# A change to a kernel

A Trainium2 kernel in raw Bass. Each change is traced through the code before it is run; then its result is given, and at the end why.

## The inputs

From the reference program:

~~~python
D_MODEL = 1024
BATCH = 1
SEQ = 256
DEPTH = 2
CHUNK = 64
N_MIXERS = 3
ALPHA = (2.0 * DEPTH) ** 0.25
BETA = (8.0 * DEPTH) ** -0.25
LN_EPS = 1e-5
RMS_EPS = 1e-6
SC_WIDTH = 3
MLA_HEADS = 8
QK_NOPE = 128
QK_ROPE = 64
V_HEAD = 128
Q_LORA = 3 * D_MODEL // 8
KV_LORA = D_MODEL // 4
ROPE_THETA = 10000.0
Q_BLOCK = 128
CONF_WIDTH = 31
D_FF = 4 * D_MODEL
N_A = len(range(0, DEPTH, N_MIXERS))
N_B = len(range(1, DEPTH, N_MIXERS))
N_C = len(range(2, DEPTH, N_MIXERS))
N_A_LAYERS = DEPTH // 2
N_B_LAYERS = DEPTH - N_A_LAYERS
EPS = 1e-6
D_RNN = D_MODEL
RG_HEADS = 4
RG_BLOCK = D_RNN // RG_HEADS
CONV_W = 4
RG_C = 8.0
HEAD_DIM = 128
N_HEADS = D_MODEL // HEAD_DIM
D_ATT = N_HEADS * HEAD_DIM
MOBA_BLOCK = 256
MOBA_TOPK = 3
Q_CHUNK = 16
NEG_INF = -1e30
_drawn_inputs = setup_inputs
def setup_inputs(seed=0):
    out = dict(first_inputs(seed))
    for name, value in second_inputs(seed + 1).items():
        if name != "x":
            out[name + "_2"] = value
    return out
def setup_inputs(seed=0):
    import zlib
    import numpy as np
    out = dict(_drawn_inputs(seed))
    spreads = {}
    factors = {'mla_g_q': 8.0,
     'mla_g_kv': 8.0,
     'mla_w_uk': 2.856,
     'norm_g_2': 8.0,
     'rg_conv_b_2': 7.553,
     'rg_b_a_2': 8.0,
     'rg_b_x_2': 8.0,
     'kv_norm_g_2': 8.0,
     'kv_mod_b_2': 8.0,
     'final_norm_g_2': 2.82}
    for name, (base, spread) in spreads.items():
        noise = np.random.default_rng([zlib.crc32(name.encode()), seed]).standard_normal(out[name].shape)
        drawn = base * np.exp(spread * noise) if base else spread * noise
        out[name] = jnp.asarray(drawn.astype(out[name].dtype))
    for name, factor in factors.items():
        out[name] = (out[name] * factor).astype(out[name].dtype)
    return out
~~~

## The kernel

This version passes the check below. Parts that the changes do not touch are left out, as marked.

~~~python
from contextlib import ExitStack
import concourse.bass as bass
import numpy as np
from concourse import mybir
F32 = mybir.dt.float32
F32R = mybir.dt.float32r
ALU = mybir.AluOpType
ACT = mybir.ActivationFunctionType
AXX = mybir.AxisListType.X
P = 128
SEQ, D, D_FF = 256, 1024, 4096
TB = SEQ // P
KT = D // P
HEADS = 8
NOPE, ROPE = 128, 64
Q_LORA, KV_LORA = 384, 256
QT, CT = Q_LORA // P, KV_LORA // P
RG_C = 8.0
ALPHA = 4.0 ** 0.25
LN_EPS, RMS_EPS = 1e-5, 1e-6
NEG_INF = -1e30
GT = 2
FFG = D_FF // (GT * P)
MXG = D // (GT * P)
SCMODS = 2
NMOD = 2 * FFG
PIECE = 2048
RAW = 3
RING = 6
# ... lines 30 to 32 left out
HRING = 3
FILL = 3
GROUPS = {"sc": MXG, "ff0": FFG, "mla": MXG, "ff1": FFG, "rg": MXG, "mo": MXG}
TAIL = {"sc": 3, "ff0": 3, "mla": MXG, "ff1": 3, "rg": 1, "mo": MXG}
def piece_table():
    t = []
    def add(phase, kind, n, cols=PIECE):
        t.append(((phase, kind, n), cols))
    for g in range(MXG):
        for kind in "ChB":
# ... lines 43 to 47 left out
    def ff(phase):
        for g in range(FFG):
            if g >= FILL:
                add(phase, "down", g - FILL)
            add(phase, "up", g)
        for g in range(FFG - FILL, FFG):
            add(phase, "down", g)
# ... lines 55 to 64 stand in the diff
        add("mla", "down", g)
    ff("ff1")
    for g in range(MXG + 1):
        if g < MXG:
# ... lines 69 to 76 left out
    for kind in ("v", "k", "qg"):
# ... lines 78 to 83 left out
PIECES = piece_table()
COLS = [c for _, c in PIECES]
PI = {key: n for n, (key, _) in enumerate(PIECES)}
# ... lines 87 to 89 left out
    return phase in ("ff0", "ff1") and (kind == "up" and g >= 2 or kind == "down" and g == FFG - 1)
def stream_table():
    t, m = [], 0
    for n, (key, _) in enumerate(PIECES):
# ... lines 94 to 100 left out
WIDTH = [COLS[n] if kind == "w" else PIECE for kind, n in STREAM]
def unit_table():
    t = []
    def attention(phase, projections):
# ... lines 105 to 110 stand in the diff
                t.extend((phase, kind, h) for kind in ("PT", "O") for h in (GT * g - 2, GT * g - 1))
# ... lines 112 to 120 stand in the diff
        if g < MXG:
            t.append(("rg", "u", g))
        if g == 0:
            t.extend([("gate", 0, 0), ("gate", 0, 1)])
# ... lines 125 to 137 left out
    for phase, groups in GROUPS.items():
        t.extend((phase, g, b) for g in range(groups - TAIL[phase]) for b in range(TB))
        t.extend((phase, g, b) for b in range(TB) for g in range(groups - TAIL[phase], groups))
    return t
DN = {key: n for n, key in enumerate(down_table())}
def last_unit(phase, kind, n):
    if kind == "up":
# ... lines 145 to 155 stand in the diff
    "hidden_high": HIDDEN,
    "hidden_low": {p: n - FILL * (p in ("ff0", "ff1")) for p, n in HIDDEN.items()},
    "token_hidden": {"ff0": FILL, "ff1": FILL},
    "turned": {"ff0": FILL, "ff1": FILL},
# ... lines 160 to 176 left out
def nth(signal, phase, i=0):
    count = 0
    if signal == "rstd_ready":
        phase, i = {"ln3": ("ln3", 2 * i), "rs1": ("ln3", 2 * i + 1)}.get(phase, (phase, i))
    for p, n in SIGNALS[signal].items():
        if p == phase:
            return count + i + 1
        count += n
    raise KeyError((signal, phase))
# ... lines 186 to 195 left out
def build(nc, weights, x_in, cols_in, consts_in, rows_in, out):
    with ExitStack() as ctx:
        def sb(name, shape, dt=F32):
            return ctx.enter_context(nc.sbuf_tensor(name, shape, dt))
        raw = sb("raw", [P, RAW, PIECE])
        w_high = sb("w_high", [P, RING, PIECE], F32R)
        w_low = sb("w_low", [P, RING, PIECE], F32R)
        x = sb("x", [P, TB, D])
        z = sb("z", [P, TB, D])
        xT_h = sb("xT_h", [P, KT, SEQ], F32R)
        xT_l = sb("xT_l", [P, KT, SEQ], F32R)
        stage = sb("stage", [P, 2, 512])
        rows = sb("rows", [P, 2, D])
        consts = sb("consts", [P, 2 * P + 2 * SEQ])
# ... lines 210 to 212 left out
        macc = sb("macc", [P, 2, SEQ])
        buf_a = sb("buf_a", [P, 2, 512])
        buf_b = sb("buf_b", [P, 2, 512])
        hT_h = sb("hT_h", [P, HRING * GT, SEQ], F32R)
        hT_l = sb("hT_l", [P, HRING * GT, SEQ], F32R)
        kT = sb("kT", [P, KT, SEQ])
        area = sb("area", [P, KT, SEQ])
        small = sb("small", [P, 85])
        ident, tri = consts[:, 0:P], consts[:, P:2 * P]
# ... lines 222 to 224 left out
        stats = small[:, 0:48].rearrange("p (b n) -> p b n", b=2 * TB)
        mv = small[:, 48:56].rearrange("p (b n) -> p b n", b=2 * TB)
        ve = small[:, 56:60]
        rstd = small[:, 60:64]
        minus_half = small[:, 79:81]
        msq = small[:, 81:85]
# ... lines 231 to 236 left out
        def col(name, n=0):
            return cols[:, COL[name] + n:COL[name] + n + 1]
# ... lines 239 to 244 left out
        Y = [[ctx.enter_context(nc.psum_tensor(f"Y{b}{h}", [P, 512], F32)) for h in range(2)] for b in range(TB)]
        bank = [ctx.enter_context(nc.psum_tensor(f"bank{n}", [P, 512], F32)) for n in range(PBANKS)]
# ... lines 247 to 252 left out
        def tok(b):
            return slice(b * P, (b + 1) * P)
        def sem(name):
            return ctx.enter_context(nc.semaphore(name))
        raw_in = [sem(f"raw_in{n}") for n in range(RAW)]
        half_high, half_low = sem("half_high"), sem("half_low")
        w_high_ready = sem("w_high_ready")
        raw_done = sem("raw_done")
        product = sem("product")
        transposed = sem("transposed")
        summed = sem("summed")
        evacuated = [sem(f"evacuated{n}") for n in range(PBANKS)]
        latent = sem("latent")
        mod_added, mod_summed, mod_read = sem("mod_added"), sem("mod_summed"), sem("mod_read")
        S = {name: sem(name) for name in SIGNALS}
# ... lines 268 to 277 stand in the diff
        gated_ready, scan_ready = sem("gated_ready"), sem("scan_ready")
        dve_chain, pool_chain = sem("dve_chain"), sem("pool_chain")
        out_ready, out_done = sem("out_ready"), sem("out_done")
        def bank_of(*key):
            return bank[UN[key] % PBANKS]
        def await_product(eng, *key):
            eng.wait_ge(product, UN[key] + 1)
        def await_evacuated(eng, *key):
            eng.wait_ge(evacuated[UN[key] % PBANKS], UN[key] // PBANKS + 1)
        def evacuates(*key):
            return evacuated[UN[key] % PBANKS]
        def await_transposed(eng, *key):
            eng.wait_ge(transposed, TR[key] + 1)
        def await_piece_used(eng, n):
# ... lines 292 to 294 left out
            elif kind in ("dq", "dkv"):
                eng.wait_ge(latent, 2 * TB - 1 if kind == "dkv" else 2 * TB)
            else:
                eng.wait_ge(product, UN[last_unit(phase, kind, i)] + 1)
        def hslot(phase, g):
            if phase == "rg":
                return GT * (g % 2) if g < MXG - 1 else 2 * GT
            return GT * (g % HRING)
        def head_tiles(phase, h):
            if phase == "mo" and h < GT * HRING:
# ... lines 305 to 310 stand in the diff
        def o_gate(h):
            return q_all[:, 2 * GT + h % (2 * GT), :]
        block = ctx.enter_context(nc.Block())
        @block.sync
        def _(sp):
            def load_row(slot, which, semaphore):
                sp.dma_start(rows[:, slot, :], rows_in[which, :].partition_broadcast(P)).then_inc(semaphore, 16)
            sp.dma_start(ident, consts_in[:, 0:P]).then_inc(ident_in_done, 16)
            for b in range(TB):
                sp.dma_start(x[:, b, :], x_in[b * P:(b + 1) * P, :]).then_inc(x_in_done[b], 16)
            start = 0
            for s, (kind, n) in enumerate(STREAM):
                if s >= RAW:
                    sp.wait_ge(raw_done, s - RAW + 1)
                src = weights[start:start + P * WIDTH[s]].rearrange("(p n) -> p n", p=P)
                sp.dma_start(raw[:, s % RAW, 0:WIDTH[s]], src).then_inc(raw_in[s % RAW], 16)
                start += P * WIDTH[s]
# ... lines 328 to 336 stand in the diff
                    if which == 2:
                        sp.wait_ge(S["scores"], nth("scores", "mla", TB * HEADS - 1))
                    load_row(0, 2 * which, gain_in)
                    load_row(1, 2 * which + 1, shift_in)
            await_evacuated(sp, "mo", "O", HEADS - 1)
            load_row(1, 8, shift_in)
            for b in range(TB):
                sp.wait_ge(out_ready, b + 1)
                sp.dma_start(out[b * P:(b + 1) * P, :], x[:, b, :]).then_inc(out_done, 16)
            sp.wait_ge(out_done, 16 * TB)
        @block.tensor
        def _(pe):
            mm = nc.tensor.matmul
            issued = [0, 0]
            def open_unit(*key):
                u = UN[key]
                if u >= PBANKS:
                    pe.wait_ge(evacuated[u % PBANKS], u // PBANKS)
                return bank[u % PBANKS]
            def in_order(*key):
                assert UN[key] == issued[0], (key, UNITS[issued[0]])
                issued[0] += 1
            def await_piece(n):
                pe.wait_ge(raw_done, AT["w", n] + 1)
            def await_xT(phase, b, q):
                pe.wait_ge(S["xT_low"], nth("xT_low", phase, 2 * b + q))
            def up_tile(dst, n, tile, kts, xh, xl, fresh=None):
                for kt in range(kts):
                    if fresh and kt % 4 == 0:
                        for b in range(TB):
                            await_xT(fresh, b, kt // 4)
                    c = (tile * kts + kt) * P
                    high, low = w_high[:, n % RING, c:c + P], w_low[:, n % RING, c:c + P]
# ... lines 370 to 373 left out
            def up(n, key, tile0=0, kts=KT, xh=xT_h, xl=xT_l, fresh=None):
                dst = open_unit(*key)
                if n:
                    await_piece(n)
                else:
                    pe.wait_ge(half_low, 1)
                up_tile(dst[:, 0:SEQ], n, tile0, kts, xh, xl, fresh)
                if n == 0:
# ... lines 382 to 400 stand in the diff
                high, low = (w[:, n % RING, :].rearrange("p (t k c) -> p t k c", t=GT, k=KT) for w in (w_high, w_low))
                for kt in range(KT):
                    if kt % 4 == 0:
                        await_xT(fresh, b, kt // 4)
# ... lines 405 to 408 left out
            def turn(phase, g):
                pe.wait_ge(S["token_hidden"], nth("token_hidden", phase, g))
# ... lines 411 to 415 left out
            def token_major(dst, n, kts, width, c0, stride, b, xh, xl, first, final, fresh=None):
                for kt in range(kts):
                    if fresh and kt % 4 == 0:
                        await_xT(fresh, b, kt // 4)
                    c = kt * stride + c0
                    high, low = w_high[:, n % RING, c:c + width], w_low[:, n % RING, c:c + width]
                    mm(dst, xh[:, kt, tok(b)], high, start=first and kt == 0, stop=False)
                    mm(dst, xh[:, kt, tok(b)], low, start=False, stop=False)
                    last = mm(dst, xl[:, kt, tok(b)], high, start=False, stop=final and kt == kts - 1)
                return last
            def across(n, key, kts, width, c0=0, stride=None, xh=xT_h, xl=xT_l, blocks=range(TB)):
                dst = open_unit(*key)
# ... lines 428 to 432 left out
            def down(phase, g, b, th=hT_h, tl=hT_l):
# ... lines 434 to 436 left out
                if th is hT_h:
                    t0 = hslot(phase, g)
# ... lines 439 to 466 left out
            def transposes(name, src, signal=None, blocks=range(TB)):
                for b in blocks:
                    if signal == "z_ready":
                        pe.wait_ge(S[signal], nth(signal, name, b))
                    for q in range(2):
                        if signal == "x_ready":
                            pe.wait_ge(S[signal], nth(signal, name, 2 * b + q))
                        for i in range(4):
                            kt = 4 * q + i
                            last = nc.tensor.transpose(Y[b][q][:, i * P:(i + 1) * P], src[:, b, kt * P:(kt + 1) * P], ident)
                        last.then_inc(transposed, 1)
# ... lines 478 to 521 left out
            def values(phase, heads):
                v = z if phase == "mla" else area_v
                for h in heads:
                    dst = open_unit(phase, "PT", h)
# ... lines 526 to 532 left out
                for h in heads:
                    dst = open_unit(phase, "O", h)
# ... lines 535 to 555 left out
            for g in range(MXG):
# ... lines 557 to 559 left out
                for kind in "ChB":
                    up(PI["sc", kind, g], ("sc", kind, g), fresh="init" if (kind, g) == ("C", 0) else None)
                if 0 < g <= MXG - TAIL["sc"]:
                    for b in range(TB):
# ... lines 564 to 621 stand in the diff
            tail("mla", xT_h, xT_l, lambda: transposes("ln2", x, "x_ready", [0]))
            feed_forward("ff1", SCMODS + FFG - 1, "ln2")
            transposes("rs1", z, "z_ready")
# ... lines 625 to 640 left out
            def moba_values(b, n):
                dst = open_unit("mo", "v", b, n)
# ... lines 643 to 670 left out
        def _(pool):
            chain = [0]
            def link(instruction):
                chain[0] += 1
                instruction.then_inc(pool_chain, 1)
                pool.wait_ge(pool_chain, chain[0])
# ... lines 677 to 686 left out
            def root(n, src, epsilon, scale=1.0):
                link(nc.gpsimd.tensor_scalar(ve[:, n], src, scale, epsilon, ALU.mult, ALU.add))
                nc.gpsimd.tensor_tensor(rstd[:, n], ve[:, n], minus_half[:, 0:n.stop - n.start], ALU.pow)\
                    .then_inc(S["rstd_ready"], 1)
# ... lines 691 to 695 left out
            def diagonals(layer):
                dst = area_f if layer == 0 else z[:, 0, :]
                for n in range(2):
                    for i in range(4):
                        t = 4 * n + i
                        last = nc.gpsimd.tensor_scalar(dst[:, t * P:(t + 1) * P], ident, mcol(f"gate{layer}", t), None, ALU.mult)
                    last.then_inc(diag_ready, 1)
            pool.wait_ge(ident_in_done, 16)
            add_accumulators(range(SCMODS))
# ... lines 705 to 713 stand in the diff
            pool.wait_ge(mod_read, NMOD)
            diagonals(0)
            roots("rs2")
            await_transposed(pool, "rs2", TB - 1, 1)
# ... lines 718 to 720 left out
        def _(act):
            done = [0]
            def split_ahead(key, ahead=AHEAD):
                while done[0] < len(PIECES) and done[0] <= PI[key] + ahead:
                    n = done[0]
                    s = AT["w", n]
                    act.wait_ge(raw_in[s % RAW], 16 * (s // RAW + 1))
                    if n >= RING:
                        await_piece_used(act, n - RING)
                    start = 0
                    if n == 0:
                        start = PIECE // 2
                        nc.scalar.copy(w_high[:, 0, 0:start], raw[:, 0, 0:start]).then_inc(half_high, 1)
                    nc.scalar.copy(w_high[:, n % RING, start:COLS[n]], raw[:, s % RAW, start:COLS[n]]).then_inc(w_high_ready, 1)
                    done[0] += 1
            def hidden_high_of(phase, g):
# ... lines 737 to 741 left out
                t0 = hslot(phase, g)
                src = buf_b[:, g % 2, :].rearrange("p (t s) -> p t s", t=GT)
                nc.scalar.copy(hT_h[:, t0:t0 + GT, :], src).then_inc(hidden_high, 1)
            def turned_high(phase, g):
                act.wait_ge(S["turned"], nth("turned", phase, g))
                src = bank_of(phase, g)[:, :].rearrange("p (t s) -> p t s", t=GT)
                nc.scalar.copy(hT_h[:, hslot(phase, g):hslot(phase, g) + GT, :], src).then_inc(hidden_high, 1)
            def norm_transposed(name, blocks=range(TB)):
                for b in blocks:
                    for q in range(2):
                        await_transposed(act, name, b, q)
                        src = Y[b][q][:, :].rearrange("p (t s) -> p t s", t=4)
# ... lines 754 to 791 left out
            def exponentials(phase, h):
                for b in range(TB):
                    keys, c = (b + 1) * P, TB * (h % 2) + b
# ... lines 795 to 813 left out
            nc.scalar.activation(cth[:, :], colrange("c"), ACT.Tanh, scale=0.5).then_inc(c_tanh, 1)
            act.wait_ge(lam_exp_in, 1)
            nc.scalar.activation(prm[:, 7, :], prm[:, 6, :], ACT.Exp, scale=-1.0).then_inc(lam_exp, 1)
            for g in range(MXG):
                split_ahead(("sc", "C", g))
                await_product(act, "sc", "C", g)
                if g >= 2:
                    await_evacuated(act, "sc", "h", g - 2)
                nc.scalar.copy(kT_f[:, (g % 2) * 512:(g % 2 + 1) * 512], bank_of("sc", "C", g)[:, :])\
                    .then_inc(evacuates("sc", "C", g), 1)
                split_ahead(("sc", "h", g))
                split_ahead(("sc", "B", g))
                await_evacuated(act, "sc", "B", g)
                hidden_high_of("sc", g)
            split_ahead(("sc", "down", MXG - 1), FILL)
# ... lines 829 to 860 stand in the diff
                    for h in heads:
                        exponentials("mla", h)
                if g < MXG:
# ... lines 864 to 869 stand in the diff
            split_ahead(("mla", "down", MXG - 1), FILL)
            norm_transposed("ln2")
            feed_forward("ff1")
            split_ahead(("ff1", "down", FFG - 1), 2)
# ... lines 874 to 880 left out
            for g in range(MXG + 1):
                i = g - 1
                if g < MXG:
                    await_product(act, "rg", "u", g)
# ... lines 885 to 897 left out
                else:
# ... lines 899 to 902 left out
                    def gate_tanhs(n, kind, half_bias):
                        await_product(act, "rg", kind, i)
                        for t in range(GT):
                            kt = GT * i + t
                            last = nc.scalar.activation(area_f[:, n * 512 + t * SEQ:n * 512 + (t + 1) * SEQ],
                                                        bank_of("rg", kind, i)[:, t * SEQ:(t + 1) * SEQ], ACT.Tanh,
                                                        scale=0.5, bias=half_bias[:, kt:kt + 1])
# ... lines 910 to 981 left out
        def _(dve):
# ... lines 983 to 985 left out
            def link(instruction):
                chain[0] += 1
                instruction.then_inc(dve_chain, 1)
                dve.wait_ge(dve_chain, chain[0])
            def f32(ap):
                return ap.bitcast(F32)
            def split_ahead(key, ahead=AHEAD):
                stop = AT["w", min(PI[key] + ahead, len(PIECES) - 1)]
                while done[0] <= stop:
                    s = done[0]
                    kind, n = STREAM[s]
                    slot = raw[:, s % RAW, :]
                    if kind == "w":
                        start = 0
                        if n == 0:
                            start = PIECE // 2
                            dve.wait_ge(half_high, 1)
                            tt(w_low[:, 0, 0:start], slot[:, 0:start], f32(w_high[:, 0, 0:start]), ALU.subtract).then_inc(half_low, 1)
                        dve.wait_ge(w_high_ready, n + 1)
                        tt(w_low[:, n % RING, start:COLS[n]], slot[:, start:COLS[n]], f32(w_high[:, n % RING, start:COLS[n]]),
                           ALU.subtract).then_inc(raw_done, 1)
                    else:
                        dve.wait_ge(raw_in[s % RAW], 16 * (s // RAW + 1))
                        if n >= 2:
                            dve.wait_ge(mod_summed, n - 1)
                        accumulators = mod_acc(n)
                        first = chain[0]
                        for kt in range(KT):
                            acc, part = accumulators[:, kt % 2, :], slot[:, kt * SEQ:(kt + 1) * SEQ]
                            if kt < 2:
                                step = ts(acc, part, cs[:, kt:kt + 1], None, ALU.mult)
                            else:
                                dve.wait_ge(dve_chain, first + kt - 1)
                                step = stt(out=acc, in0=part, scalar=cs[:, kt:kt + 1], in1=acc, op0=ALU.mult, op1=ALU.add)
                            if kt < KT - 1:
                                step.then_inc(dve_chain, 1)
                                chain[0] += 1
                        step.then_inc(raw_done, 1)
                    done[0] += 1
# ... lines 1025 to 1036 left out
            def await_rstd(name, b):
                dve.wait_ge(S["rstd_ready"], nth("rstd_ready", name, b))
# ... lines 1039 to 1098 left out
            def layer_norms(name, phase, before, between, after, m=None, lows=True):
                last_piece = (phase, "down", GROUPS[phase] - 1)
                split_ahead(last_piece, before)
                layer_norm_sums(name, phase, 0)
                layer_norm_apply(name, 0)
                if m is not None:
                    read_mod(m)
                if m == NMOD - 1:
                    modulation_parameters()
                split_ahead(last_piece, between)
                if lows:
# ... lines 1110 to 1116 stand in the diff
                for g in range(FFG):
                    split_ahead((phase, "up", g), AHEAD if g else AHEAD - 1)
                    if g >= 2:
                        read_mod(m0 + g - 2)
                    dve.wait_ge(relu, nth("relu", phase, g))
                    if 2 <= g < FILL + 2:
                        dve.wait_ge(S["turned"], nth("turned", phase, g - 2))
                    squared = stt(out=buf_b[:, g % 2, :], in0=bank_of(phase, g)[:, :], scalar=0.0, in1=buf_a[:, g % 2, :],
                                  op0=ALU.max, op1=ALU.mult)
                    squared.then_inc(S["token_hidden"] if g < FILL else evacuates(phase, g), 1)
# ... lines 1127 to 1130 left out
            def softmax(phase, heads):
                for h in heads:
                    for b in range(TB):
                        keys, c = (b + 1) * P, TB * (h % 2) + b
# ... lines 1135 to 1189 left out
            for g in range(MXG):
# ... lines 1191 to 1193 left out
                tt(ch[:, :, 2:], bank_of("sc", "h", g)[:, :].rearrange("p (t s) -> p t s", t=GT),
                   kT_f[:, (g % 2) * 512:(g % 2 + 1) * 512].rearrange("p (t s) -> p t s", t=GT), ALU.mult)\
                    .then_inc(evacuates("sc", "h", g), 1)
                split_ahead(("sc", "h", g))
                await_evacuated(dve, "sc", "h", g)
# ... lines 1199 to 1207 left out
                if g == MXG - 1:
                    read_mod(0)
                await_product(dve, "sc", "B", g)
                tt(buf_b[:, g % 2, :], bank_of("sc", "B", g)[:, :], area_f[:, 1024:1536], ALU.mult).then_inc(evacuates("sc", "B", g), 1)
# ... lines 1212 to 1277 stand in the diff
            layer_norms("ln2", "mla", 2, FILL, FILL)
            feed_forward("ff1", SCMODS + FFG - 1)
            layer_norms("ln3", "ff1", 0, 2, 2, NMOD - 1, lows=False)
            for b in range(TB):
# ... lines 1282 to 1286 left out
            for g in range(MXG + 1):
                if g < MXG:
                    uc = kT[:, 2 * (g % 2):2 * (g % 2) + 2, :]
                    await_evacuated(dve, "rg", "u", g)
# ... lines 1291 to 1342 left out
            for g in range(MXG + 1):
# ... lines 1344 to 1346 left out
                if g < MXG:
# ... lines 1348 to 1350 left out
                    t0 = 2 * GT + GT * (g % 2)
# ... lines 1352 to 1364 left out
def tiles(w, kts, width=P):
    k, n = w.shape
    return w.reshape(kts, P, n // width, width).transpose(1, 2, 0, 3).reshape(P, -1)
def k_major(w, kts):
    return w.reshape(kts, P, w.shape[1]).transpose(1, 0, 2).reshape(P, -1)
def piece_of(i, phase, kind, g):
    sl = slice(g * GT * P, (g + 1) * GT * P)
    if kind == "down":
        w = {"sc": i["sc_w_out"][0], "ff0": i["ff_w2"][0], "mla": i["mla_w_o"][0], "ff1": i["ff_w2"][1],
             "rg": i["rg_w_out_2"][0], "mo": i["att_w_out_2"][0]}[phase]
        return k_major(w[sl, :], GT)
    if phase == "sc":
        return tiles(i["sc_w_in"][0][:, "BCh".index(kind) * D:][:, sl], KT)
    if kind == "up":
# ... lines 1379 to 1391 stand in the diff
            return k_major(i["mla_w_uv"][0].reshape(KV_LORA, HEADS * P), CT)
        uq = i["mla_w_uq"][0].reshape(Q_LORA, HEADS, NOPE + ROPE)
        heads = (GT * g, GT * g + 1)
        (a, b), (c, d) = [(uq[:, h, NOPE:NOPE + ROPE // 2], uq[:, h, NOPE + ROPE // 2:]) for h in heads]
# ... lines 1396 to 1404 left out
    for kind, n in STREAM:
# ... lines 1406 to 1422 left out
    return np.ascontiguousarray(np.concatenate([of[name] for name in COL_WIDTHS], axis=1))
def constants():
    r = np.arange(P)
    tri = np.where(r[None, :] > r[:, None], np.float32(NEG_INF), np.float32(0))
    freq = np.float32(10000.0) ** (-np.arange(0, ROPE, 2, dtype=np.float32) / np.float32(ROPE))
# ... lines 1428 to 1434 stand in the diff
    i = {name: np.asarray(a) for name, a in inputs.items()}
    rows = np.stack([i["ln_mix_g"][0], i["ln_mix_b"][0], i["ln_ff_g"][0], i["ln_ff_b"][0],
                     i["ln_mix_g"][1], i["ln_mix_b"][1], i["ln_ff_g"][1], i["ln_ff_b"][1], i["final_norm_g_2"]])
    arrays = {"weights": pack_weights(i), "x_in": np.ascontiguousarray(i["x"][0]), "cols_in": pack_cols(i),
# ... lines 1439 to 1445 left out
~~~

## The check

Each version is built for the chip and then run in the instruction-level simulator with its race detector on. The run must end, and the outputs must be finite and agree with the reference within bounds. A version can fail by a data race, a semaphore race, a deadlock, NaN or inf, wrong values, a read of memory that it has not written, or a refusal by the build. The simulator fills memory that was never written with NaN and refuses most reads of bytes that still belong to an earlier tile.

## Change 1, to the kernel above

~~~diff
--- before.py
+++ after.py
@@ -55,10 +55,9 @@
     ff("ff0")
     add("mla", "dkv", 0)
     for n in range(2):
-        add("mla", "dq", n, KT // 2 * Q_LORA)
-    add("mla", "kpe", 0)
+        add("mla", "dq", n, KT // 2 * (Q_LORA + ROPE))
+    add("mla", "uv", 0)
     add("mla", "uk", 0)
-    add("mla", "uv", 0)
     for g in range(MXG):
         add("mla", "q", g, 2 * GT * QT * P)
     for g in range(MXG):
@@ -105,6 +104,8 @@
         for g in range(MXG + 1):
             if g < MXG:
                 t.extend((phase, kind, g) for kind in projections)
+            if phase == "mla" and g == 0:
+                t.extend([("mla", "v", 1, 0), ("mla", "v", 1, 1)])
             if phase == "mo" and g == MXG:
                 t.extend([("gate", 1, 0), ("gate", 1, 1)])
             if g:
@@ -112,9 +113,8 @@
     for g in range(MXG):
         t.extend(("sc", kind, g) for kind in "ChB")
     t.extend(("ff0", g) for g in range(FFG))
-    t.extend([("mla", "tkv"), ("mla", "kpe"), ("mla", "k", 0), ("mla", "k", 1)])
-    t.extend([("mla", "tq", 0), ("mla", "tq", 1), ("mla", "k", 2), ("mla", "k", 3)])
-    t.extend(("mla", "v", b, n) for b in range(TB) for n in range(2))
+    t.extend([("mla", "tkv", 0), ("mla", "tq", 0), ("mla", "tkv", 1), ("mla", "v", 0, 0), ("mla", "v", 0, 1)])
+    t.extend([("mla", "k", 0), ("mla", "k", 1), ("mla", "tq", 1), ("mla", "kpe"), ("mla", "k", 2), ("mla", "k", 3)])
     attention("mla", ("qn", "qp"))
     t.extend(("ff1", g) for g in range(FFG))
     for g in range(MXG + 1):
@@ -145,11 +145,11 @@
         return (phase, n)
     if phase == "mla" and kind == "q":
         return ("mla", "qp", n)
-    return {"kpe": ("mla", "kpe"), "uk": ("mla", "k", 3), "uv": ("mla", "v", 1, 1),
+    return {"uk": ("mla", "k", 3), "uv": ("mla", "v", 1, 1),
             "ax": ("rg", "x", n), "v": ("mo", "v", TB - 1, n // 2)}.get(kind, (phase, kind, n))
-LAYER_NORMS = {"ln0": TB, "ln1": TB, "latent": 2, "ln2": TB, "ln3": TB}
+LAYER_NORMS = {"ln0": TB, "ln1": TB, "latent": 2 * TB, "ln2": TB, "ln3": TB}
 SQUARES = {"rs1": TB, "rs2": TB, "rs3": TB}
-ROOTS = {"ln0": TB, "ln1": TB, "latent": 2, "ln2": TB, "ln3": 2 * TB, "rs2": TB, "rs3": TB}
+ROOTS = {"ln0": TB, "ln1": TB, "latent": 2 * TB, "ln2": TB, "ln3": 2 * TB, "rs2": TB, "rs3": TB}
 HIDDEN = {"sc": MXG, "ff0": FFG, "ff1": FFG, "rg": MXG}
 SIGNALS = {
     "relu": {"ff0": FFG, "ff1": FFG},
@@ -268,10 +268,10 @@
         relu, hidden_high, hidden_low = S["relu"], S["hidden_high"], S["hidden_low"]
         x_in_done = [sem(f"x_in_done{b}") for b in range(TB)]
         ident_in_done, consts_in_done, cols_in_done = sem("ident_in_done"), sem("consts_in_done"), sem("cols_in_done")
-        gain_in, shift_in = sem("gain_in"), sem("shift_in")
+        gain_in, shift_in, key_turn_in = sem("gain_in"), sem("shift_in"), sem("key_turn_in")
         ones_ready, c_tanh, lam_exp_in, lam_exp = sem("ones_ready"), sem("c_tanh"), sem("lam_exp_in"), sem("lam_exp")
         prm_ready, diag_ready = sem("prm_ready"), sem("diag_ready")
-        lora_ready, lora_high, lora_low, rope_ready = sem("lora_ready"), sem("lora_high"), sem("lora_low"), sem("rope_ready")
+        kpe_ready, lora_ready, lora_high, lora_low, rope_ready = sem("kpe_ready"), sem("lora_ready"), sem("lora_high"), sem("lora_low"), sem("rope_ready")
         conv_ready, uc_high, uc_low = sem("conv_ready"), sem("uc_high"), sem("uc_low")
         gate_tanh, decay_ready, ratio_ready, root_ready = sem("gate_tanh"), sem("decay_ready"), sem("ratio_ready"), sem("root_ready")
         square_ready, rg_hidden = sem("square_ready"), sem("rg_hidden")
@@ -305,6 +305,8 @@
                 return hT_h, hT_l, h
             return xT_h, xT_l, h % (GT * HRING) if phase == "mo" else h
         area_v = area_f.rearrange("p (b n) -> p b n", b=TB)
+        cos_k, sin_k = (buf_a[:, 1, 2 * P + n * TB * ROPE:2 * P + (n + 1) * TB * ROPE].rearrange("p (b r) -> p b r", b=TB)
+                        for n in range(2))
         q_all = flat(rows).rearrange("p (h s) -> p h s", s=SEQ)
         def q_tile(phase, h):
             return q_all[:, h if phase == "mla" else h % (2 * GT), :]
@@ -328,9 +330,12 @@
                 if s == 0:
                     sp.dma_start(cols[:, :], cols_in).then_inc(cols_in_done, 16)
                 if s == RAW:
-                    sp.dma_start(consts[:, P:], consts_in[:, P:]).then_inc(consts_in_done, 16)
+                    sp.dma_start(consts[:, P:], consts_in[:, P:2 * P + 2 * SEQ]).then_inc(consts_in_done, 16)
                 key = PIECES[n][0] if kind == "w" else None
                 which = {("sc", "down", 0): 0, ("ff0", "up", 8): 1, ("ff1", "up", 0): 2, ("ff1", "up", 8): 3}.get(key)
+                if key == ("mla", "uk", 0):
+                    await_evacuated(sp, "ff0", FFG - 1)
+                    sp.dma_start(buf_a[:, 1, 2 * P:], consts_in[:, 2 * P + 2 * SEQ:]).then_inc(key_turn_in, 16)
                 if which is not None:
                     if which in (1, 3):
                         sp.wait_ge(S["x_ready"], nth("x_ready", f"ln{which - 1}", 2 * TB - 1))
@@ -382,19 +387,6 @@
                     await_piece(n)
                 in_order(*key)
                 up_tile(dst[:, SEQ:], n, tile0 + 1, kts, xh, xl).then_inc(product, 1)
-            def feature_block(dst, n, b, fresh):
-                await_piece(n)
-                for tile in range(GT):
-                    o = dst[:, tile * SEQ + b * P:tile * SEQ + (b + 1) * P]
-                    for kt in range(KT):
-                        if tile == 0 and kt % 4 == 0:
-                            await_xT(fresh, b, kt // 4)
-                        c = (tile * KT + kt) * P
-                        high, low = w_high[:, n % RING, c:c + P], w_low[:, n % RING, c:c + P]
-                        mm(o, high, xT_h[:, kt, tok(b)], start=kt == 0, stop=False)
-                        mm(o, high, xT_l[:, kt, tok(b)], start=False, stop=False)
-                        last = mm(o, low, xT_h[:, kt, tok(b)], start=False, stop=kt == KT - 1)
-                return last
             def up_block(dst, n, b, fresh):
                 await_piece(n)
                 o = dst[:, b * SEQ:(b + 1) * SEQ]
@@ -564,58 +556,68 @@
                         down("sc", g - 1, b)
             tail("sc", early=lambda: transposes("ln0", x, "x_ready", [0]), m=SCMODS - 1)
             feed_forward("ff0", SCMODS, "ln0", lambda: transposes("ln1", x, "x_ready", [0]))
-            def latents(b):
+            def latent_kv(b):
+                i = PI["mla", "dkv", 0]
                 for q in range(2):
                     await_xT("ln1", b, q)
-                i = PI["mla", "dkv", 0]
                 await_piece(i)
                 token_major(Y[b][1][:, 0:KV_LORA], i, KT, KV_LORA, 0, KV_LORA, b, xT_h, xT_l, True, True).then_inc(latent, 1)
-                for n in range(2):
-                    i = PI["mla", "dq", n]
-                    await_piece(i)
-                    last = token_major(Y[b][0][:, 0:Q_LORA], i, KT // 2, Q_LORA, 0, Q_LORA, b, xT_h[:, 4 * n:4 * n + 4, :],
-                                       xT_l[:, 4 * n:4 * n + 4, :], n == 0, n == 1)
-                last.then_inc(latent, 1)
-            latents(0)
-            transposes("ln1", x, "x_ready", [1])
-            kpe = open_unit("mla", "kpe")
-            feature_block(kpe, PI["mla", "kpe", 0], 0, "ln1")
-            latents(1)
+            def latent_q(b, n):
+                i, width = PI["mla", "dq", n], Q_LORA + ROPE
+                await_piece(i)
+                last = token_major(Y[b][0][:, 0:width], i, KT // 2, width, 0, width, b, xT_h[:, 4 * n:4 * n + 4, :],
+                                   xT_l[:, 4 * n:4 * n + 4, :], n == 0, n == 1)
+                if n == 1:
+                    last.then_inc(latent, 1)
             cqn = flat(buf_a)[:, 0:TB * Q_LORA].rearrange("p (b n) -> p b n", b=TB)
             ckvn = buf_b[:, 0, :].rearrange("p (b n) -> p b n", b=TB)
-            dst = open_unit("mla", "tkv")
-            pe.wait_ge(lora_ready, 1)
-            for kt in range(CT):
-                for b in range(TB):
-                    last = nc.tensor.transpose(dst[:, (kt * TB + b) * P:(kt * TB + b + 1) * P],
-                                               ckvn[:, b, kt * P:(kt + 1) * P], ident)
-            in_order("mla", "tkv")
-            last.then_inc(product, 1)
-            in_order("mla", "kpe")
-            feature_block(kpe, PI["mla", "kpe", 0], 1, "ln1").then_inc(product, 1)
-            pe.wait_ge(lora_low, 1)
+            def turn_latent(kind, b):
+                src, kts, count = (ckvn, CT, 2 * b + 1) if kind == "tkv" else (cqn, QT, 2 * b + 2)
+                dst = open_unit("mla", kind, b)
+                pe.wait_ge(lora_ready, count)
+                for kt in range(kts):
+                    last = nc.tensor.transpose(dst[:, kt * P:(kt + 1) * P], src[:, b, kt * P:(kt + 1) * P], ident)
+                in_order("mla", kind, b)
+                last.then_inc(product, 1)
             ckv = (hT_h[:, QT:QT + CT, :], hT_l[:, QT:QT + CT, :])
-            for n in range(4):
-                if n == 2:
-                    for b in range(TB):
-                        dst = open_unit("mla", "tq", b)
-                        pe.wait_ge(lora_ready, 2)
-                        for kt in range(QT):
-                            last = nc.tensor.transpose(dst[:, kt * P:(kt + 1) * P], cqn[:, b, kt * P:(kt + 1) * P], ident)
-                        in_order("mla", "tq", b)
-                        last.then_inc(product, 1)
-                up(PI["mla", "uk", 0], ("mla", "k", n), 2 * n, CT, *ckv)
-            for b in range(TB):
+            def latent_values(b):
                 for n in range(2):
                     across(PI["mla", "uv", 0], ("mla", "v", b, n), CT, 512, n * 512, D, *ckv, blocks=[b])
+            latent_kv(0)
+            latent_q(0, 0)
+            transposes("ln1", x, "x_ready", [1])
+            latent_q(0, 1)
+            latent_kv(1)
+            turn_latent("tkv", 0)
+            latent_q(1, 0)
+            turn_latent("tq", 0)
+            latent_q(1, 1)
+            turn_latent("tkv", 1)
+            pe.wait_ge(lora_low, 1)
+            latent_values(0)
             pe.wait_ge(lora_low, 3)
+            for n in range(4):
+                up(PI["mla", "uk", 0], ("mla", "k", n), 2 * n, CT, *ckv)
+                if n == 1:
+                    turn_latent("tq", 1)
+                    dst = open_unit("mla", "kpe")
+                    for b in range(TB):
+                        pe.wait_ge(kpe_ready, b + 1)
+                        last = nc.tensor.transpose(dst[:, tok(b)], macc[:, b, P:2 * P], ident)
+                    in_order("mla", "kpe")
+                    last.then_inc(product, 1)
             def project(g):
+                if g == 0:
+                    pe.wait_ge(lora_low, 4)
                 for i, kind in enumerate(("qn", "qp")):
                     up(PI["mla", "q", g], ("mla", kind, g), GT * i, QT, hT_h, hT_l)
+                if g == 0:
+                    latent_values(1)
             def await_q(g):
                 await_evacuated(pe, "mla", "qn", g)
-                pe.wait_ge(rope_ready, g + 2)
+                pe.wait_ge(rope_ready, g + 1)
                 if g == 0:
+                    await_evacuated(pe, "mla", "kpe")
                     for b, n in ((0, 1), (1, 0), (1, 1)):
                         await_evacuated(pe, "mla", "v", b, n)
             attention("mla", project, await_q)
@@ -705,9 +707,11 @@
             roots("ln0")
             add_accumulators(range(SCMODS, SCMODS + FFG - 1))
             roots("ln1")
-            for n in range(2):
-                pool.wait_ge(S["var_ready"], nth("var_ready", "latent", n))
-                root(slice(TB * n, TB * (n + 1)), msq[:, TB * n:TB * (n + 1)], RMS_EPS)
+            for b in range(TB):
+                for i in range(2):
+                    n = TB * i + b
+                    pool.wait_ge(S["var_ready"], nth("var_ready", "latent", 2 * b + i))
+                    root(slice(n, n + 1), msq[:, n:n + 1], RMS_EPS)
             roots("ln2")
             add_accumulators(range(SCMODS + FFG - 1, NMOD))
             roots("ln3", "rs1")
@@ -829,32 +833,36 @@
             norm_transposed("ln0")
             feed_forward("ff0")
             split_ahead(("ff0", "down", FFG - 1), 3)
+            split_ahead(("mla", "uv", 0), 0)
             norm_transposed("ln1", [0])
-            split_ahead(("mla", "kpe", 0), 0)
             norm_transposed("ln1", [1])
-            split_ahead(("mla", "uv", 0), 0)
-            await_evacuated(act, "mla", "tkv")
-            nc.scalar.copy(hT_h[:, QT:QT + CT, :], stage[:, 0, :].rearrange("p (t s) -> p t s", t=CT)).then_inc(lora_high, 1)
-            split_ahead(("mla", "uv", 0), 1)
+            split_ahead(("mla", "uk", 0), 0)
+            def latent_high(kind, b):
+                await_evacuated(act, "mla", kind, b)
+                t0, kts, src = (QT, CT, buf_b[:, 1, b * CT * P:(b + 1) * CT * P]) if kind == "tkv" else (0, QT, stage[:, b, 0:QT * P])
+                nc.scalar.copy(hT_h[:, t0:t0 + kts, tok(b)], src.rearrange("p (t s) -> p t s", t=kts)).then_inc(lora_high, 1)
             def keys(n):
                 await_product(act, "mla", "k", n)
                 nc.scalar.copy(kT[:, 2 * n:2 * n + 2, :], bank_of("mla", "k", n)[:, :].rearrange("p (t s) -> p t s", t=2))\
                     .then_inc(evacuates("mla", "k", n), 1)
-            keys(0)
-            keys(1)
-            for b in range(TB):
-                await_evacuated(act, "mla", "tq", b)
-                src = stage[:, b, 0:QT * P].rearrange("p (t s) -> p t s", t=QT)
-                nc.scalar.copy(hT_h[:, 0:QT, tok(b)], src).then_inc(lora_high, 1)
-            keys(2)
-            keys(3)
-            split_ahead(("mla", "uk", 0))
-            for b in range(TB):
+            def latent_values(b):
                 for n in range(2):
                     await_product(act, "mla", "v", b, n)
                     nc.scalar.copy(z[:, b, n * 512:(n + 1) * 512], bank_of("mla", "v", b, n)[:, :])\
                         .then_inc(evacuates("mla", "v", b, n), 1)
-            split_ahead(("mla", "uv", 0))
+            latent_high("tkv", 0)
+            split_ahead(("mla", "q", 0), 0)
+            latent_high("tq", 0)
+            latent_high("tkv", 1)
+            latent_values(0)
+            keys(0)
+            keys(1)
+            latent_high("tq", 1)
+            await_product(act, "mla", "kpe")
+            nc.scalar.copy(area[:, 4, :], bank_of("mla", "kpe")[:, 0:SEQ]).then_inc(evacuates("mla", "kpe"), 1)
+            keys(2)
+            keys(3)
+            split_ahead(("mla", "q", 2), 0)
             for g in range(MXG + 1):
                 heads = (GT * g - 2, GT * g - 1)
                 if g:
@@ -864,6 +872,8 @@
                     await_product(act, "mla", "qn", g)
                     nc.scalar.mul(q_all[:, GT * g:GT * (g + 1), :], bank_of("mla", "qn", g)[:, :].rearrange("p (t s) -> p t s", t=2),
                                   float(NOPE + ROPE) ** -0.5).then_inc(evacuates("mla", "qn", g), 1)
+                    if g == 0:
+                        latent_values(1)
                     split_ahead(("mla", "q", g))
                 if g:
                     outputs_high("mla", heads)
@@ -1110,7 +1120,10 @@
                     low_transposed(name, 0)
                 layer_norm_sums(name, phase, 1)
                 layer_norm_apply(name, 1)
-                split_ahead(last_piece, after)
+                if callable(after):
+                    after()
+                else:
+                    split_ahead(last_piece, after)
                 if lows:
                     low_transposed(name, 1)
             def feed_forward(phase, m0):
@@ -1212,66 +1225,81 @@
                 hidden_low_of("sc", g)
             layer_norms("ln0", "sc", 2, FILL, FILL, SCMODS - 1)
             feed_forward("ff0", SCMODS)
-            layer_norms("ln1", "ff0", 2, 3, 4, SCMODS + FFG - 2)
-            dve.wait_ge(consts_in_done, 16)
             cqn = flat(buf_a)[:, 0:TB * Q_LORA].rearrange("p (b n) -> p b n", b=TB)
             ckvn = buf_b[:, 0, :].rearrange("p (b n) -> p b n", b=TB)
-            split_ahead(("mla", "uk", 0), 0)
-            def latent_squares(i, half, width):
-                n = slice(TB * i, TB * (i + 1))
-                for b in range(TB):
-                    dve.wait_ge(latent, 2 * b + i + 1)
-                    last = nc.vector.bn_stats(stats[:, TB * i + b, 0:6], Y[b][half][:, 0:width])
-                link(last)
-                for b in range(TB):
-                    last = nc.vector.bn_aggr(mv[:, TB * i + b, :], stats[:, TB * i + b, 0:6])
-                link(last)
-                link(tt(msq[:, n], mv[:, n, 0], mv[:, n, 0], ALU.mult))
-                tt(msq[:, n], msq[:, n], mv[:, n, 1], ALU.add).then_inc(S["var_ready"], 1)
-            def latent_normed(i, normed, half, width):
-                await_rstd("latent", i)
-                for b in range(TB):
-                    last = ts(normed[:, b, :], Y[b][half][:, 0:width], rstd[:, TB * i + b:TB * i + b + 1], None, ALU.mult)
-                last.then_inc(lora_ready, 1)
-            def rope(n, *key):
+            def latent_squares(i, b):
+                n, src = TB * i + b, Y[b][0][:, 0:Q_LORA] if i else Y[b][1][:, 0:KV_LORA]
+                dve.wait_ge(latent, 2 * b + i + 1)
+                link(nc.vector.bn_stats(stats[:, n, 0:6], src))
+                link(nc.vector.bn_aggr(mv[:, n, :], stats[:, n, 0:6]))
+                stt(out=msq[:, n:n + 1], in0=mv[:, n, 0:1], scalar=mv[:, n, 0:1], in1=mv[:, n, 1:2], op0=ALU.mult, op1=ALU.add)\
+                    .then_inc(S["var_ready"], 1)
+            def latent_normed(i, b):
+                n, src = TB * i + b, Y[b][0][:, 0:Q_LORA] if i else Y[b][1][:, 0:KV_LORA]
+                await_rstd("latent", 2 * b + i)
+                ts((cqn if i else ckvn)[:, b, :], src, rstd[:, n:n + 1], None, ALU.mult).then_inc(lora_ready, 1)
+            def latent_gained(i, b):
+                kts, gain, unit = (QT, "g_q", ("mla", "tq", b)) if i else (CT, "g_kv", ("mla", "tkv", b))
+                dst = stage[:, b, 0:QT * P] if i else buf_b[:, 1, b * CT * P:(b + 1) * CT * P]
+                await_product(dve, *unit)
+                for kt in range(kts):
+                    last = ts(dst[:, kt * P:(kt + 1) * P], bank_of(*unit)[:, kt * P:(kt + 1) * P], col(gain, kt), None, ALU.mult)
+                last.then_inc(evacuates(*unit), 1)
+            def latent_low(i, b):
+                dve.wait_ge(lora_high, 2 * b + i + 1)
+                t0, kts, src = (0, QT, stage[:, b, 0:QT * P]) if i else (QT, CT, buf_b[:, 1, b * CT * P:(b + 1) * CT * P])
+                tt(hT_l[:, t0:t0 + kts, tok(b)], src.rearrange("p (t s) -> p t s", t=kts), f32(hT_h[:, t0:t0 + kts, tok(b)]),
+                   ALU.subtract).then_inc(lora_low, 1)
+            def rope_key(b):
+                k, half = Y[b][0][:, Q_LORA:Q_LORA + ROPE], ROPE // 2
+                straight, crossed = macc[:, b, 0:ROPE], macc[:, b, ROPE:2 * ROPE]
+                dve.wait_ge(latent, 2 * b + 2)
+                dve.wait_ge(key_turn_in, 16)
+                tt(straight, k, cos_k[:, b, :], ALU.mult)
+                tt(crossed[:, 0:half], k[:, half:], sin_k[:, b, 0:half], ALU.mult)
+                link(tt(crossed[:, half:], k[:, 0:half], sin_k[:, b, half:], ALU.mult))
+                for n in range(2):
+                    last = tt(macc[:, b, P + n * ROPE:P + (n + 1) * ROPE], straight, crossed, ALU.add)
+                last.then_inc(kpe_ready, 1)
+            layer_norms("ln1", "ff0", 3, 4, lambda: latent_squares(0, 0), SCMODS + FFG - 2)
+            dve.wait_ge(consts_in_done, 16)
+            def rope(g):
+                key = ("mla", "qp", g)
                 await_product(dve, *key)
                 src = bank_of(*key)
-                scale = float(NOPE + ROPE) ** -0.5 if n < 4 else 1.0
+                scale = float(NOPE + ROPE) ** -0.5
                 stt(out=area[:, 5, :], in0=src[:, 0:SEQ], scalar=scale, in1=cosT, op0=ALU.mult, op1=ALU.mult)
                 stt(out=area[:, 6, :], in0=src[:, SEQ:], scalar=scale, in1=sinT, op0=ALU.mult, op1=ALU.mult).then_inc(evacuates(*key), 1)
                 await_evacuated(dve, *key)
-                tt(area[:, n, :], area[:, 5, :], area[:, 6, :], ALU.add).then_inc(rope_ready, 1)
-            latent_squares(0, 1, KV_LORA)
-            latent_normed(0, ckvn, 1, KV_LORA)
-            await_product(dve, "mla", "tkv")
-            for kt in range(CT):
-                last = ts(stage[:, 0, kt * SEQ:(kt + 1) * SEQ], bank_of("mla", "tkv")[:, kt * SEQ:(kt + 1) * SEQ], col("g_kv", kt), None, ALU.mult)
-            last.then_inc(evacuates("mla", "tkv"), 1)
-            latent_squares(1, 0, Q_LORA)
-            dve.wait_ge(lora_high, 1)
-            tt(hT_l[:, QT:QT + CT, :], stage[:, 0, :].rearrange("p (t s) -> p t s", t=CT),
-               f32(hT_h[:, QT:QT + CT, :]), ALU.subtract).then_inc(lora_low, 1)
-            dve.wait_ge(lora_low, 1)
-            latent_normed(1, cqn, 0, Q_LORA)
-            rope(4, "mla", "kpe")
-            split_ahead(("mla", "uv", 0), 0)
-            for b in range(TB):
-                await_product(dve, "mla", "tq", b)
-                for kt in range(QT):
-                    last = ts(stage[:, b, kt * P:(kt + 1) * P], bank_of("mla", "tq", b)[:, kt * P:(kt + 1) * P], col("g_q", kt), None, ALU.mult)
-                last.then_inc(evacuates("mla", "tq", b), 1)
-            for b in range(TB):
-                dve.wait_ge(lora_high, b + 2)
-                tt(hT_l[:, 0:QT, tok(b)], stage[:, b, 0:QT * P].rearrange("p (t s) -> p t s", t=QT),
-                   f32(hT_h[:, 0:QT, tok(b)]), ALU.subtract).then_inc(lora_low, 1)
-            split_ahead(("mla", "uv", 0), 2)
+                tt(area[:, g, :], area[:, 5, :], area[:, 6, :], ALU.add).then_inc(rope_ready, 1)
+            latent_normed(0, 0)
+            split_ahead(("mla", "uk", 0), 0)
+            latent_squares(1, 0)
+            latent_gained(0, 0)
+            latent_squares(0, 1)
+            latent_normed(1, 0)
+            latent_low(0, 0)
+            latent_normed(0, 1)
+            rope_key(0)
+            latent_gained(1, 0)
+            latent_gained(0, 1)
+            latent_squares(1, 1)
+            latent_low(1, 0)
+            latent_low(0, 1)
+            latent_normed(1, 1)
+            rope_key(1)
+            split_ahead(("mla", "q", 0), 0)
+            latent_gained(1, 1)
+            latent_low(1, 1)
+            split_ahead(("mla", "q", 1), 0)
             for g in range(MXG + 1):
                 heads = (GT * g - 2, GT * g - 1)
                 if g:
                     softmax("mla", heads)
                 if g < MXG:
-                    dve.wait_ge(rope_ready, g + 1)
-                    rope(g, "mla", "qp", g)
+                    if g:
+                        dve.wait_ge(rope_ready, g)
+                    rope(g)
                     split_ahead(("mla", "q", g))
                 if g:
                     outputs_low("mla", heads)
@@ -1379,13 +1407,11 @@
         return tiles(i["ff_w1"][int(phase[2])][:, sl], KT)
     if phase == "mla":
         if kind == "dq":
-            return k_major(i["mla_w_dq"][0][g * 4 * P:(g + 1) * 4 * P, :], KT // 2)
+            rope_key = i["mla_w_dkv"][0][:, KV_LORA:]
+            return k_major(np.concatenate([i["mla_w_dq"][0], rope_key], axis=1)[g * 4 * P:(g + 1) * 4 * P, :], KT // 2)
         dkv = i["mla_w_dkv"][0]
         if kind == "dkv":
             return k_major(dkv[:, 0:KV_LORA], KT)
-        if kind == "kpe":
-            a, b = dkv[:, KV_LORA:KV_LORA + ROPE // 2], dkv[:, KV_LORA + ROPE // 2:]
-            return tiles(np.concatenate([a, b, a, b, b, a, b, a], axis=1), KT)
         if kind == "uk":
             return tiles(i["mla_w_uk"][0].reshape(KV_LORA, HEADS * P), CT)
         if kind == "uv":
@@ -1428,7 +1454,8 @@
     angle = (np.arange(SEQ, dtype=np.float32)[:, None] * freq[None, :]).T
     cos, sin = np.cos(angle)[r % (ROPE // 2)], np.sin(angle)[r % (ROPE // 2)]
     sin = np.where((r % ROPE < ROPE // 2)[:, None], -sin, sin)
-    return np.concatenate([np.eye(P), tri, cos, sin], axis=1).astype(np.float32)
+    by_token = [t[0:ROPE, b * P:(b + 1) * P].T for t in (cos, sin) for b in range(TB)]
+    return np.concatenate([np.eye(P), tri, cos, sin, *by_token], axis=1).astype(np.float32)
 def kernel(**inputs):
     import concourse.bacc as bacc
     from concourse.bass_utils import run_bass_kernel_spmd
~~~

### Trace

1. The diff, in order.
   - Pieces: `kpe` goes, `dq` widens to 4·448 = 1792 columns, and `uv` comes before `uk`.
   - Units: the latent units are reordered and split by block; v(1,·) moves behind qn0 and qp0.
   - Counts: `latent` becomes 4 in `LAYER_NORMS` and `ROOTS`; `last_unit` loses `kpe`.
   - Semaphores `key_turn_in` and `kpe_ready` are new; `cos_k` and `sin_k` are views of `buf_a[:, 1, 256:512]`.
   - SP: the consts load is narrowed, and a key-table DMA follows the `uk` load.
   - PE: `feature_block` goes; the latent sequence is rewritten, and transposes of `macc` make the rope key.
   - Pool: four one-column roots.
   - ACT: splits are reordered; `latent_high` copies per block; the key copy goes to `area[:, 4, :]`.
   - DVE: `after` may be a callable; latent and rope code is rewritten.
   - Host: `dq` packing, and 256 extra constant columns.

2. Shapes. `cqn` covers flat `buf_a` 0:768. `cos_k` starts at 512+256 = 768 and each table has 2·64 = 128 columns, so the tables end at 1024 with no overlap. The host order cos b0, cos b1, sin b0, sin b1 fits the two views. `consts` is 256+512 = 768 wide, and the DMA takes `consts_in[:, P:2 * P + 2 * SEQ]`. A `dq` product is 448 columns of one bank, within the Trainium skill's 512-column limit for one matmul output. The declaration of `consts_in` is left out.

3. Who fills the key tables before the read? SP does `await_evacuated(sp, "ff0", FFG - 1)`, then the DMA with `key_turn_in` +16. The ff0 unit 15 is evacuated by the DVE `stt` that reads `buf_a[:, 1, :]`, so the old reader is finished. `rope_key` waits `key_turn_in` at 16, the full count that the skill page on DMA demands. Can SP deadlock there? The `uk` load is issued before the wait, and all ff0 pieces precede it in the stream. It closes. Whether layer norm uses `buf_a` as scratch is left out.

4. Piece ring of 6. Number the end of the stream's weights: down12 0, up15 1, down13 2, down14 3, down15 4, dkv 5, dq0 6, dq1 7, uv 8, uk 9, q0 10, q1 11, q2 12. ACT's uv split before `norm_transposed("ln1", [0])` needs down13 used. Might this cross PE's early transposes? They need `x_ready` of block 0, posted by DVE's `layer_norm_apply(name, 0)` after `before` = 3, which reaches only dq1; dq1 needs up15. DVE's uv split comes after that apply. No cycle shows; the body of `tail` is left out. q0 needs down15, q1 needs dkv (`latent` 3), and q2 needs dq0 (`latent` 4).

5. `latent` order on PE: kv0, q0, kv1, q1 gives 1, 2, 3, 4. `latent_squares` waits 2b+i+1: 1, 2, 3, 4. The reuse waits are 3 for `dkv` and 4 for `dq`. Does the callable deadlock? `latent_squares(0, 0)` runs before `low_transposed(name, 1)` and waits for 1; `latent_kv(0)` needs only block 0's xT, whose low part DVE wrote earlier. The transposes of block 1 need `layer_norm_apply(name, 1)`, which also precedes it. Closed.

6. `var_ready`: DVE calls squares (0,0), (1,0), (0,1), (1,1), indices 0 to 3. Pool waits 2b+i in the same order and writes column TB·i+b. `latent_normed` waits index 2b+i and reads that column. Mean squared plus variance in one `stt` follows a linked `bn_aggr`. Correct.

7. `lora_ready` is raised for kv0, q0, kv1, q1; `turn_latent` waits 1, 2, 3, 4 accordingly. `lora_high` on ACT: tkv0, tq0, tkv1, tq1. `latent_low` runs (0,0), (1,0), (0,1), (1,1), waiting 1 to 4 in turn. PE waits `lora_low` 1 for v of block 0, 3 for the keys, and 4 before `project(0)`. Every hT region read is complete at its wait.

8. Units and banks. From 24 + 16 = 40: tkv0 40, tq0 41, tkv1 42, v00 43, v01 44, k0 45, k1 46, tq1 47, kpe 48, k2 49, k3 50, qn0 51, qp0 52, v10 53, v11 54. PE issues them so, hence `in_order` holds. Y takes four of the eight PSUM banks; with three for units, v00 waits for tkv0, v01 for tq0, k0 for tkv1, k1 for v00, tq1 for v01, kpe for k0, k2 for k1, k3 for tq1, qn0 for kpe, qp0 for k2, v10 for k3. DVE's `latent_gained` supplies those of the tkv and tq units, and ACT's order v0, k0, k1, kpe, k2, k3 supplies the rest.

9. Cross-engine walk. DVE's `latent_low(0, 0)` needs ACT's tkv0, which needs only `latent_gained(0, 0)`. `latent_gained(1, 1)` needs tq1, which needs `lora_ready` 4, v01 evacuated and k0, k1; those need `lora_low` 3, all earlier on DVE. DVE's q1 split waits for ACT past `keys(3)`; k3 needs tq1 evacuated, by the earlier `latent_gained(1, 1)`, and kpe issued, and kpe needs `kpe_ready` 2 from the earlier `rope_key(1)`. PE's q0 piece is split by DVE earlier. No cycle.

10. `rope_key`: Y[b][0] columns 384:448 are read after `latent` 2b+2, one PSUM operand with one SBUF operand each. The crossed halves are k[32:]·(−sin) and k[:32]·sin, matching the removed `b, a` layout. The Trainium skill warns that DVE needs a semaphore for same-engine read-after-write; `link` stands on the last of three products, behind which the strictly FIFO engine has the other two. Both copies land in `macc[:, b, 128:256]`, transposed to 128 feature rows by token.

11. Is `macc` still an accumulator? `read_mod(16)` runs on DVE inside ln1 before `rope_key`; its body is left out, though its name and index imply the last ff0 sum. The next modulation piece belongs to ff1. DVE reaches it only after waiting for qp0, issued after kpe, so PE has read `macc`.

12. Y reuse: PE waits `lora_ready` 4 and `kpe_ready` 2 before attention, covering all DVE reads of Y. During the latents PE writes Y[1] while DVE reads Y[0], different banks. `buf_b[:, 1]` and `stage` have separate halves for each block.

13. Removed waits. `rope_ready` now counts from g=0: `rope(g)` raises g+1 and `await_q` waits g+1, with kpe awaited through its bank. `v00` is not in the list, but k1's reuse of its bank covers it. ACT writes z[:, 0] only after `lora_low` 1, beyond both layer-norm applies.

14. Weighing: no fault follows from the printed lines. The riskiest new access is the table DMA into `buf_a[:, 1, 256:]`, closed by the ff0 evacuation wait and `key_turn_in`; next is `macc`, closed by program order after `read_mod`. The remaining doubt is in left-out bodies. A pass is forecast.

Verdict before the run: it passes the check (chance of passing: 81 in 100).

### Result

The version passed the check.

## Why change 1 passed

A near version failed with a data race:

~~~text
PsumBankConflict: PSUM bank conflict (core 0): PE WRITE(Y01) and the earlier Activation READ(Y01) both use PSUM bank 1, partitions 0-31, and nothing orders them: the earlier instruction is Activation instruction #105 and engine PE is only synchronized with Activation instructions through #104.
Prior Instruction I-6646 : ACT TensorCopy wait:S[transposed]>=10 out=[dt.float32r@xT_h_set+1024:[[2048, 128], [256, 4], [1, 128]]] in=[dt.float32@Y01_set:[[512, 128], [1, 512]]]  update:S[xT_high]++1
[cut]
~~~

From that version to this one:

~~~diff
--- before.py
+++ after.py
@@ -559,6 +559,8 @@
             def latent_kv(b):
                 i = PI["mla", "dkv", 0]
+                for q in range(2):
+                    await_xT("ln1", b, q)
                 await_piece(i)
-                token_major(Y[b][1][:, 0:KV_LORA], i, KT, KV_LORA, 0, KV_LORA, b, xT_h, xT_l, True, True, "ln1").then_inc(latent, 1)
+                token_major(Y[b][1][:, 0:KV_LORA], i, KT, KV_LORA, 0, KV_LORA, b, xT_h, xT_l, True, True).then_inc(latent, 1)
             def latent_q(b, n):
                 i, width = PI["mla", "dq", n], Q_LORA + ROPE
~~~

The riskiest place is the reuse of a Y bank as a product accumulator just after it held the transposes of "ln1". ACT copies both `Y[b][0]` and `Y[b][1]` into `xT_h`. `latent_kv(b)` then writes `Y[b][1][:, 0:KV_LORA]` with its very first matmul. The new function keeps `for q in range(2):` and `await_xT("ln1", b, q)` ahead of that matmul, so both halves have been read out before PE overwrites either bank. The old `latents(b)` had the same loop.

The near version passed `"ln1"` as `fresh` to `token_major` instead. There `await_xT(fresh, b, kt // 4)` runs for half 1 only at kt = 4, which is enough for the operand, but kt 0 to 3 already write `Y01`. The message names that pair: PE WRITE(Y01) against the ACT copy to `xT_h_set+1024`, that is kt 4 to 7 of block 0, with PE synchronized only through #104.

The rule is in the message and in the skill's PSUM page: two engines on one bank and quadrant must be ordered. That the `xT_low` wait also covers ACT's copy is likely through DVE's `low_transposed`, whose body is left out; the run without a conflict agrees.

On a chip. No chip run of this version is shown, and a pass in the simulator leaves that open.

The trace in hindsight. The forecast was right, but no step examined the wait that the near version lacks. Step 5 only noted that "`latent_kv(0)` needs only block 0's xT". Step 12 on Y reuse covered DVE's later reads, not ACT's transposed copies. Its sentence "PE writes Y[1] while DVE reads Y[0]" is also too narrow: `latent_q(0, 0)` may write `Y[0][0]` while `latent_squares(0, 0)` reads `Y[0][1]`, and only the half keeps the banks apart there.

Step 8 is false: "From 24 + 16 = 40". The sc units are 4·3 = 12 and ff0 has 16, so tkv0 is unit 28 and v11 is 42, not 54. The bank pairs depend only on the distance between units, so they stand.

Steps 3, 4, 8 and 11 rested partly on left-out lines: layer-norm scratch, `tail`, `PBANKS`, and `read_mod` with the stream order. The pass settles for the simulator that these raised no fault.

To carry over. When a PSUM bank that held transposes becomes a matmul accumulator, check that the wait for the old contents' readers stands before the first matmul into it; a per-tile operand wait inside the loop may cover that bank's readers too late.
